# A change to a kernel

A Trainium2 kernel in raw Bass. Each change is traced through the code before it is run; then its result is given, and at the end why.

## The inputs

From the reference program:

~~~python
D_MODEL = 1024
BATCH = 1
SEQ = 1024
DEPTH = 2
DEC_BATCH = 8
DEC_SEQ = 8
PAST_LEN = 4096
PAGE_SIZE = 128
HEAD_DIM = 64
NSA_HEADS = 12
NSA_KV_HEADS = 2
NSA_GROUP = NSA_HEADS // NSA_KV_HEADS
NSA_WIDTH = NSA_HEADS * HEAD_DIM
NSA_KV_WIDTH = NSA_KV_HEADS * HEAD_DIM
CMP_BLOCK = 64
CMP_HIDDEN = 128
SLC_BLOCK = CMP_BLOCK
SLC_TOPN = 16
WINDOW = 512
Q_CHUNK = 64
FORCED_SCORE = 1e4
XATTN_HEADS = 4
XATTN_WIDTH = XATTN_HEADS * HEAD_DIM
N_MEM = 256
POOL_WINDOWS = (2, 4, 8, 16)
POOL_GROUPS = len(POOL_WINDOWS)
POOL_GROUP_DIM = 192
POOL_WIDTH = POOL_GROUPS * POOL_GROUP_DIM
POOL_STATE = max(POOL_WINDOWS) - 1
MIX_WIDTH = NSA_WIDTH + XATTN_WIDTH
NSA_IN_WIDTH = NSA_WIDTH + 6 * NSA_KV_WIDTH + 3 * NSA_HEADS + XATTN_WIDTH
POOL_IN_WIDTH = POOL_WIDTH + XATTN_WIDTH
D_FF = 2816
CONV_WIDTH = 3
REL_BUCKETS = 32
REL_MAX_DIST = 128
N_NSA_LAYERS = (DEPTH + 1) // 2
N_POOL_LAYERS = DEPTH // 2
EPS = 1e-6
NEG_INF = -1e30
kernel_name = 'nsa_pool_hybrid_decode_step'
~~~

The reference program's inputs, by name, type and shape:

~~~text
x_prompt: float32 [1, 1024, 1024]
x_sample: float32 [8, 8, 1024]
cache_nsa_kv: float32 [1, 320, 128, 4, 2, 64]
cache_nsa_win: float32 [1, 8, 512, 2, 2, 64]
cache_mem_kv: float32 [2, 8, 256, 2, 4, 64]
state_pool: float32 [1, 8, 15, 768]
state_ffn_conv: float32 [2, 8, 2, 5632]
page_table: int32 [8, 32]
mem_prompt: float32 [1, 256, 1024]
rel_bias: float32 [32, 12]
g_mix: float32 [2, 1024]
g_mem: float32 [2, 1024]
g_ffn: float32 [2, 1024]
w_in_nsa: float32 [1, 1024, 1828]
q_gain_nsa: float32 [1, 64]
k_gain_nsa: float32 [1, 64]
cmp_pos: float32 [1, 2, 64, 64]
cmp_w1: float32 [1, 2, 64, 64, 128]
cmp_b1: float32 [1, 2, 128]
cmp_w2: float32 [1, 2, 128, 64]
cmp_b2: float32 [1, 2, 64]
w_in_pool: float32 [1, 1024, 1024]
w_pool_grp: float32 [1, 4, 192, 192]
pool_scale: float32 [1, 768]
w_mem_kv: float32 [2, 1024, 512]
xq_gain: float32 [2, 64]
xk_gain: float32 [2, 64]
w_out: float32 [2, 1024, 1024]
w_up: float32 [2, 1024, 5632]
conv_w: float32 [2, 3, 5632]
conv_b: float32 [2, 5632]
w_down: float32 [2, 2816, 1024]
~~~

## The kernel

This version passes the check below. Parts that the changes do not touch are left out, as marked.

~~~python
from contextlib import ExitStack
import math
import numpy as np
import concourse.bass as bass
from concourse import mybir
F32 = mybir.dt.float32
F32R = mybir.dt.float32r
I32 = mybir.dt.int32
ALU = mybir.AluOpType
ACT = mybir.ActivationFunctionType
X = mybir.AxisListType.X
P = 128
# ... lines 13 to 17 left out
TE = SEQ + TS
T = TE + 4
# ... lines 20 to 24 left out
G, R = 2, 6
# ... lines 26 to 50 left out
NT = ((0, 512), (512, 512), (1024, T - 1024))
CUTS = 3
CUT = T // CUTS
Z_Q, Z_KS, Z_KW, Z_XQ, Z_KC, Z_VC, Z_VS, Z_VW, Z_GATE = 0, 6, 7, 8, 10, 11, 12, 13, 14
NZ = 15
NORMED = 10
WHOLE = NORMED + 2
# ... lines 58 to 81 left out
        self.nc, self.ctx, self.ins, self.outs = nc, ctx, ins, outs
        self.made, self.at = 0, {}
        self.sems_of, self.sems = None, []
        self.cleared = []
    def sb(self, ctx, name, shape, dtype=F32):
        self.made += 1
        t = ctx.enter_context(self.nc.sbuf_tensor(f"{name}_{self.made}", shape, dtype))
        self.at[t.name] = self.nc.sbuf_base - 4 * math.prod(shape[1:])
        return t
# ... lines 91 to 96 left out
    def sem(self, ctx, name):
        if self.sems_of is not ctx:
            self.sems_of, self.sems = ctx, []
            ctx.callback(self.retire, self.sems)
        self.made += 1
        self.sems.append(self.nc.alloc_semaphore(f"{name}_{self.made}"))
        return self.sems[-1]
# ... lines 104 to 120 left out
def bank_set(k, s):
    return k.ps[:, 3 * s:3 * s + 3, :].rearrange("p b n -> p (b n)")[:, 0:T]
# ... lines 123 to 159 left out
class Scaled:
    def __init__(self, k, ctx, x, out, gain, room, loaded=None):
# ... lines 162 to 172 left out
    def act(self, act, between=lambda i: None):
        for i in range(KC):
            if self.loaded and i % 2 == 0:
                act.wait_ge(self.loaded[i // 2], 16)
            act.activation(self.out[0][:, i, :], self.x[:, i, :], ACT.Copy, scale=self.gain[:, i:i + 1]).then_inc(self.rounded, 1)
# ... lines 178 to 183 left out
        for done, cols, src, after in ((self.tail_rooted, slice(SEQ, T), self.tail(), self.tail_summed),
# ... lines 185 to 188 left out
    def tail(self):
        return self.k.ps[:, 2, 0:T - SEQ]
    def body(self):
        return self.k.ps[:, 6:8, :].rearrange("p b n -> p (b n)")
    def dve(self, dve, between=lambda i: None):
        for i in range(KC):
            dve.wait_ge(self.rounded, i + 1)
            dve.scalar_tensor_tensor(out=self.out[1][:, i, :], in0=self.x[:, i, :], scalar=self.gain[:, i:i + 1],
                                     in1=self.out[0][:, i, :].bitcast(F32), op0=ALU.mult, op1=ALU.subtract).then_inc(self.split, 1)
# ... lines 198 to 210 left out
    def pe(self, pe):
        ones = self.k.cst["ones"][:, :]
        pe.wait_ge(self.added, KC)
        pe.matmul(self.tail(), ones, self.acc[:, SEQ:T], start=True, stop=True).then_inc(self.tail_summed, 1)
# ... lines 215 to 225 left out
class Split:
# ... lines 227 to 230 left out
    def act(self, act):
        for rows, i in self.chunks:
            act.activation(self.out[0][0:rows, i, :], self.src[0:rows, i, :], ACT.Copy).then_inc(self.rounded, 1)
    def dve(self, dve):
        for n, (rows, i) in enumerate(self.chunks):
            dve.wait_ge(self.rounded, n + 1)
            dve.tensor_tensor(self.out[1][0:rows, i, :], self.src[0:rows, i, :], self.out[0][0:rows, i, :].bitcast(F32),
                              ALU.subtract).then_inc(self.split, 1)
# ... lines 239 to 242 left out
class Weights:
    def __init__(self, k, ctx, name, cols, over=None):
# ... lines 245 to 263 left out
    def part(self, k, pool, t, j, s, cols):
# ... lines 265 to 269 left out
        pool.tensor_tensor(low, whole, high.bitcast(F32), ALU.subtract).then_inc(self.split, 1)
# ... lines 271 to 279 left out
        only = only or range(len(terms))
# ... lines 281 to 300 left out
def project(k, name, w, w_src, n, terms, make_tokens, read, following=(), late_load=None, next_w=None):
    cols = len(terms) * P
    with ExitStack() as ctx:
        taken = k.sem(ctx, name + "_taken")
# ... lines 305 to 340 left out
        def _(pe):
# ... lines 342 to 344 left out
            def multiply(m, j, s):
                ready = (lambda i: tokens.wait_chunk(pe, i)) if isinstance(m, int) and m == 0 else None
                pe.wait_ge(taken, m + 1)
# ... lines 348 to 353 left out
        def _(dve):
            dve.sem_inc(taken, 2)
            tokens.dve(dve)
            def take(m, j, s):
                w.wait_product(dve, m)
                read(dve, m, s).then_inc(taken, 1)
# ... lines 360 to 368 left out
def first_stage(k, ctx, w, x, x_loaded, parts, z, gain):
# ... lines 370 to 374 left out
    top = NZ * T // 8 * 8 - 2 * wide
# ... lines 376 to 419 left out
    taken = k.sem(ctx, "w_in0_taken")
# ... lines 421 to 466 left out
    def _(pool):
        w.start_pool(pool)
        for layer in range(2):
            pool.wait_ge(w_rounded, 2 * layer + 2)
            pool.tensor_tensor(w_low[layer][:, half(1), :], mem_w[:, half(1), :], w_high[layer][:, half(1), :].bitcast(F32),
                               ALU.subtract).then_inc(w_split[1], 1)
        pairs(pool, NZ, lambda m, j, s: w.part(k, pool, m, j, s, cols))
        tokens.wait_summed(pool)
        pool.memset(z[:, 0:NZ, TE:T], 0.0)
    @block.tensor
    def _(pe):
# ... lines 478 to 516 left out
        def multiply(m, j, s):
            ready = (lambda i: tokens.wait_chunk(pe, i)) if isinstance(m, int) and m == 0 else None
            pe.wait_ge(taken, m + 1)
# ... lines 520 to 523 left out
        def sums():
            pe.wait_ge(taken, 3)
# ... lines 526 to 529 left out
    def _(act):
# ... lines 531 to 534 left out
        def round_memory(layer, h):
            for i in range(h * HALF, (h + 1) * HALF):
                act.activation(mem_high[layer][:, i, :], mem[:, i, :], ACT.Copy, scale=c["g_mem"][:, layer, i:i + 1]).then_inc(mem_rounded, 1)
        def round_weights(layer, h):
            act.wait_ge(w_loaded[2 * layer + h], 16)
            act.activation(w_high[layer][:, half(h), :], mem_w[:, half(h), :], ACT.Copy).then_inc(w_rounded, 1)
# ... lines 541 to 575 left out
    def _(dve):
        def split_memory(layer, h):
            for i in range(h * HALF, (h + 1) * HALF):
                dve.wait_ge(mem_rounded, layer * KC + i + 1)
                dve.scalar_tensor_tensor(out=mem_low[layer][:, i, :], in0=mem[:, i, :], scalar=c["g_mem"][:, layer, i:i + 1],
                                         in1=mem_high[layer][:, i, :].bitcast(F32), op0=ALU.mult, op1=ALU.subtract).then_inc(mem_split, 1)
        def split_weights(layer):
            dve.wait_ge(w_rounded, 2 * layer + 1)
            dve.tensor_tensor(w_low[layer][:, half(0), :], mem_w[:, half(0), :], w_high[layer][:, half(0), :].bitcast(F32),
                              ALU.subtract).then_inc(w_split[0], 1)
# ... lines 586 to 599 left out
        dve.sem_inc(taken, 2)
# ... lines 601 to 606 left out
        dve.reciprocal(rms_token[:, :], rms_token[:, :])
        split_memory(1, 0)
        split_memory(1, 1)
        split_weights(1)
        dve.drain()
        scale(0)
        dve.wait_ge(w_split[1], 2)
        def between(i):
            if i == KC - 3:
                dve.wait_ge(row_ready, 1)
                dve.tensor_copy(row[:, :], row_bank).then_inc(row_copied, 1)
            if i == KC - 1:
                scale(1)
                finish(0)
        tokens.dve(dve, between)
        def take(m, j, s):
            w.wait_product(dve, m)
            for zm, r, banks in with_banks(k, s, z[:, m, :], tokens.rms):
                if isinstance(m, int) and m < 2:
                    last = dve.tensor_copy(zm, banks)
                else:
                    last = dve.tensor_tensor(zm, banks, r, ALU.mult)
            last.then_inc(taken, 1)
        def scale_first():
            finish(1)
            tokens.invert(dve)
            for m in range(2):
                dve.tensor_tensor(z[:, m, 0:TE], z[:, m, 0:TE], tokens.rms[:, 0:TE], ALU.mult)
        pairs(dve, NZ, take, scale_first)
    w.finish_stage(NZ, ())
def front(k, z, zs, spare, comp_k, comp_v, w1, gates):
    nc, c = k.nc, k.cst
    HN = 2 * NORMED
    OWN = NCP // 2
    QP = PAGES * 2 * G
    QO = OWN * 2 * G
    WIDE = QP + QO
    names = HEADS + COMPRESSION
    QB = 4
    units = [(m, a, cols) for m in range(NORMED) for a, cols in NT]
    SPREAD_IN = 15
    with ExitStack() as ctx:
        for name in names:
            c[name] = k.sb(ctx, name, CONSTANTS[name])
        row_len = 2 * L2 * G * 2
        rows = [spare[:, :, :].rearrange("p a n -> p (a n)")[:, 0:(PAGES + 1) * row_len].rearrange("p (a n) -> p a n", a=PAGES + 1),
# ... lines 653 to 661 stand in the diff
        sq, rms = (rows[0][:, 4 * x:4 * x + 4, :].rearrange("p a n -> p (a n)")[:, 0:B * NCS + NCP] for x in range(2))
        clamped = k.sem(ctx, "page_table_clamped")
        attention_loaded = k.sem(ctx, "attention_constants_loaded")
        gates_on = k.sem(ctx, "gates_sigmoid")
        gates_turned = k.sem(ctx, "gates_turned")
        gates_copied = k.sem(ctx, "gates_copied")
        near_loaded = k.sem(ctx, "near_bias_loaded")
        values_turned = k.sem(ctx, "values_turned")
        values_copied = k.sem(ctx, "values_copied")
        c_loaded = k.sem(ctx, "front_constants_loaded")
        heads_loaded = k.sem(ctx, "head_constants_loaded")
        tables = k.sem(ctx, "tables_ready")
        w_loaded = k.sem(ctx, "cmp_weights_loaded")
        rows_loaded = [k.sem(ctx, f"cmp_rows_loaded{s}") for s in range(2)]
        head_squared = k.sem(ctx, "head_squared")
        head_summed = k.sem(ctx, "head_summed")
        head_rooted = k.sem(ctx, "head_rooted")
        head_inverted = k.sem(ctx, "head_inverted")
# ... lines 680 to 685 stand in the diff
        hidden = k.sem(ctx, "cmp_hidden_summed")
        bias_ready = k.sem(ctx, "cmp_bias_ready")
        active = k.sem(ctx, "cmp_activated")
        mapped = k.sem(ctx, "cmp_mapped")
        finished = k.sem(ctx, "cmp_finished")
        own_moved = k.sem(ctx, "cmp_own_moved")
        own_written = k.sem(ctx, "cmp_own_written")
        squared = k.sem(ctx, "cmp_squared")
        summed = k.sem(ctx, "cmp_squares_summed")
        rooted = k.sem(ctx, "cmp_rooted")
        block = ctx.enter_context(nc.Block())
        head_sums = k.ps[0:HN, 4:4 + CUTS, 0:CUT]
        key_sums = k.ps[:, 4:6, :].rearrange("p b n -> p (b n)")[:, 0:B * NCS + NCP]
        def pages_of(b):
            return PAGES + (1 if b == 0 else OWN if b == B - 1 else 0)
        def hidden_bank(b, kv, cols):
            return k.ps[:, b % 2, kv * WIDE:kv * WIDE + cols]
        def mapped_keys(b, n):
            return k.ps[:, 2 + b % 2, 0:n]
        def mapped_values(b, n):
            return k.ps[0:n, 2 + b % 2, P:2 * P]
        def key_cols(b):
            return slice(b * NCS, b * NCS + (NCS if b < B else NCP))
        @block.sync
        def _(sp):
            for name in HEADS:
                sp.dma_start(c[name][:], k.ins[name]).then_inc(heads_loaded, 16)
            for kv in range(2):
                sp.dma_start(w1[:, kv, :, :], k.ins["cmp_w1"][:, kv, :, :]).then_inc(w_loaded, 16)
            for name in COMPRESSION:
                sp.dma_start(c[name][:], k.ins[name]).then_inc(c_loaded, 16)
            sp.wait_ge(clamped, 1)
            for b in range(B):
                if b >= 2:
                    sp.wait_ge(hidden, b - 1)
                load_some_pages(k, sp, mybir.EngineType.SP, b, 0, PAGES // 2, k.ins["cmp_pages"], rows[b % 2], rows_loaded[b % 2])
            for name in ATTENTION:
                sp.dma_start(c[name][:], k.ins[name]).then_inc(attention_loaded, 16)
            sp.wait_ge(hidden, B)
            load_near_bias(k, sp, near_loaded)
# ... lines 726 to 733 stand in the diff
            pool.wait_ge(attention_loaded, 16 * len(ATTENTION))
            pool.wait_ge(near_loaded, 16)
            pool.memset(k.block_bias, NEG)
            pool.drain()
            pool.tensor_tensor(k.edge_bias, k.near_bias[:, :, 0:1].broadcast_to([P, H, P]),
                               c["edge_mask"][:, :].rearrange("p (h n) -> p h n", h=1).broadcast_to([P, H, P]), ALU.add)
            pool.tensor_copy(k.block_bias[:, :, 14:18], k.near_bias[:, :, CB - 1:256:CB])
            pool.tensor_copy(k.block_bias[:, :, 0:14], k.near_bias[:, :, 0:1].broadcast_to([P, H, 14]))
            pool.drain().then_inc(tables, 1)
        @block.tensor
        def _(pe):
            pe.wait_ge(heads_loaded, 16 * len(HEADS))
            for m in range(NORMED):
                pe.wait_ge(head_squared, m + 1)
                for cut in range(CUTS):
                    last = pe.matmul(head_sums[:, cut, :], c["head_pick"][:, m, :], head_sq[:, m % 2, cut * CUT:(cut + 1) * CUT],
                                     start=m == 0, stop=m == NORMED - 1)
                last.then_inc(head_summed, 1)
            def spread_tile(m):
                for u in range(m * len(NT), (m + 1) * len(NT)):
                    _, a, cols = units[u]
                    if u >= 3:
                        pe.wait_ge(normed, u - 2)
                    for part in range(2):
                        last = pe.matmul(k.ps[:, 4 + u % 3, 0:cols], spread_w[:, m, :], rstd_parts[:, part, a:a + cols],
                                         start=part == 0, stop=part == 1)
                    last.then_inc(spread, 1)
            def hidden_layer(b, between=()):
                cols = pages_of(b) * 2 * G
                pe.wait_ge(rows_loaded[b % 2], (b // 2 + 1) * (16 * PAGES))
                if b >= 2:
                    pe.wait_ge(active, b - 1)
                todo = list(between)
                for kv in range(2):
                    for l2 in range(L2):
                        view = rows[b % 2][:, 0:pages_of(b), :].rearrange("p a (k l c) -> p k l a c", k=2, l=L2)[:, kv, l2, :, :]
                        last = pe.matmul(hidden_bank(b, kv, cols), w1[:, kv, l2, :], view, start=l2 == 0, stop=l2 == L2 - 1)
                        if todo and l2 % 12 == 11:
                            spread_tile(todo.pop(0))
                last.then_inc(hidden, 1)
                for m in todo:
                    spread_tile(m)
            def second(b):
                pe.wait_ge(active, min(b, B - 1) + 1)
                if b >= 2:
# ... lines 779 to 806 left out
            pe.wait_ge(w_loaded, 32)
            pe.wait_ge(pos_placed, 1)
            hidden_layer(0)
            pe.wait_ge(gates_on, 1)
            for t in range(QT):
                last = pe.transpose(k.ps[:, 2 + 5 * (t // 4), (t % 4) * P:(t % 4 + 1) * P], z[:, Z_GATE, t * P:(t + 1) * P], c["ident"][:, :])
            last.then_inc(gates_turned, 1)
            pe.wait_ge(spread_rounded, 1)
            for b in range(1, B):
                if b == 1:
                    pe.wait_ge(head_split, 1)
                if b == B - 1:
                    pe.wait_ge(own_written, 2 * G)
                hidden_layer(b, range((b - 1) * 5, b * 5) if b < 3 else ())
                if 3 <= b < 3 + 2 * G:
                    own_move(b - 3)
                if b == 1:
                    pe.wait_ge(gates_copied, 1)
                second(b - 1)
            turn_values(0)
            turn_values(1)
            second(B - 1)
            turn_values(2)
            turn_values(3)
            second(B)
            pe.wait_ge(squared, 1)
            for a, w in ((0, B * NCS), (B * NCS, NCP)):
                last = pe.matmul(key_sums[:, a:a + w], c["halves"][:, :], sq[:, a:a + w], start=True, stop=True)
            last.then_inc(summed, 1)
        @block.vector
        def _(dve):
            table = c["page_table"][:, :]
            dve.tensor_scalar(table, table, 0, k.n_pages - 1, ALU.max, ALU.min).then_inc(clamped, 1)
            dve.wait_ge(c_loaded, 16 * len(COMPRESSION))
            dve.tensor_copy(rows[0][:, PAGES, :].rearrange("p (n c) -> p n c", c=2 * G),
                            c["cmp_pos"][:, :, :].rearrange("p k (l o) -> p (k l) o", o=1).broadcast_to([P, 2 * L2, 2 * G])).then_inc(pos_placed, 1)
            dve.wait_ge(head_rooted, 1)
            dve.reciprocal(head_rstd, head_rstd).then_inc(head_inverted, 1)
            dve.wait_ge(hidden, 1)
            dve.tensor_tensor(bias[:, 0:2], k.ps[:, 0, 0:2 * WIDE].rearrange("p (k n) -> p k n", k=2)[:, :, QP],
                              c["cmp_b1"][:, :], ALU.add).then_inc(bias_ready, 1)
            dve.wait_ge(gates_turned, 1)
            for half in range(2):
                turned_gates = k.ps[:, 2 + 5 * half, :].rearrange("p (t n) -> p t n", t=QB)
                for branch, j in enumerate((1, 2, 0)):
                    last = dve.tensor_copy(gates[:, QB * half:QB * half + QB, :, :, branch].rearrange("p t r g -> p t g r"),
# ... lines 853 to 859 stand in the diff
                dve.scalar_tensor_tensor(out=z[:, m, a:a + cols], in0=z[:, m, a:a + cols], scalar=c["gains"][:, m:m + 1],
                                         in1=k.ps[:, 4 + u % 3, 0:cols], op0=ALU.mult, op1=ALU.mult).then_inc(normed, 1)
            def finish(b):
                n = NCS if b < B else NCP
                dve.wait_ge(mapped, b + 1)
                dve.tensor_scalar(kc[:, key_cols(b)], mapped_keys(b, n), c["cmp_b2k"][:, 0:1], None, ALU.add)
                dve.tensor_tensor(comp_v[0:n, b, :], mapped_values(b, n), c["cmp_b2v"][0:n, :], ALU.add).then_inc(finished, 1)
            for b in range(1, B):
                if b < 3:
                    for u in range((b - 1) * SPREAD_IN, b * SPREAD_IN):
                        scale(u)
                elif b < 3 + 2 * G:
                    kv, g = (b - 3) // G, (b - 3) % G
                    ov = rows[1][:, PAGES:PAGES + OWN, :].rearrange("p a (k l g c) -> p k g l a c", k=2, l=L2, g=G)[:, kv, g, :, :, :]
                    dve.wait_ge(own_moved, b - 2)
                    dve.tensor_copy(ov, k.ps[:, 7, :].rearrange("p (a c l) -> p l a c", l=L2, c=2)).then_inc(own_written, 1)
                finish(b - 1)
            def copy_values(i):
                dve.wait_ge(hidden, B)
                dve.wait_ge(values_turned, i + 1)
                dve.tensor_copy(k.vals[:, i // 2, 4 * (i % 2):4 * (i % 2) + 4, :],
                                k.ps[:, 6 + i % 2, :].rearrange("p (t n) -> p t n", t=4)).then_inc(values_copied, 1)
            copy_values(0)
            copy_values(1)
            finish(B - 1)
            finish(B)
            dve.drain()
            dve.tensor_tensor(sq[:, :], kc[:, :], kc[:, :], ALU.mult).then_inc(squared, 1)
            copy_values(2)
            copy_values(3)
            dve.wait_ge(rooted, 1)
            dve.reciprocal(rms[:, :], rms[:, :])
            dve.drain()
            for b in (slice(0, B), slice(B, B + 1)):
                n = NCS if b.start == 0 else NCP
                at = slice(0, B * NCS) if b.start == 0 else key_cols(B)
                dve.scalar_tensor_tensor(out=comp_k[:, b, 0:n], in0=kc[:, at].rearrange("p (b n) -> p b n", n=n), scalar=c["gains"][:, Z_KS:Z_KS + 1],
                                         in1=rms[:, at].rearrange("p (b n) -> p b n", n=n), op0=ALU.mult, op1=ALU.mult)
        @block.scalar
        def _(act):
            def load_half(b, a=PAGES // 2, e=PAGES):
                load_some_pages(k, act, mybir.EngineType.Activation, b, a, e, k.ins["cmp_pages"], rows[b % 2], rows_loaded[b % 2])
            for m in range(NORMED):
                if m >= 2:
                    act.wait_ge(head_summed, m - 1)
                act.activation(head_sq[:, m % 2, :], z[:, m, :], ACT.Square).then_inc(head_squared, 1)
                if m == 1:
                    act.wait_ge(clamped, 1)
                if 1 <= m <= 8:
                    at = PAGES // 2 + (m - 1) % 4 * 4
                    load_half((m - 1) // 4, at, at + 4)
            act.wait_ge(head_summed, NORMED)
# ... lines 912 to 918 stand in the diff
                act.wait_ge(hidden, b + 1)
                if b >= 2:
                    act.wait_ge(mapped, b - 1)
                for kv in range(2):
                    last = act.activation(hid[:, b % 2, kv, 0:cols].rearrange("p (g a c) -> p a g c", g=G, c=2),
                                          hidden_bank(b, kv, cols).rearrange("p (a g c) -> p a g c", g=G, c=2), ACT.Gelu_apprx_tanh, bias=bias[:, kv:kv + 1])
                last.then_inc(active, 1)
                if b + 2 < B:
                    load_half(b + 2)
            act.wait_ge(summed, 1)
            act.activation(rms[:, :], key_sums, ACT.Sqrt, bias=c["norm_bias"][:, Z_KS:Z_KS + 1],
                           scale=c["norm_scale"][:, Z_KS:Z_KS + 1]).then_inc(rooted, 1)
def prompt_attention(k, z, gates, area, comp_k, comp_v, mix):
    nc, c = k.nc, k.cst
    WK = WINDOW + P
    CUTW = 3 * P
    NEAR = 2 * P
    SMALL = 4 * P
    RING = 3
    PERIODS = [(i, x) for i in range(R) for x in range(QT // 2)]
# ... lines 939 to 944 stand in the diff
        sel_small = k.sb(ctx, "logits_selected_small", [P, RING, G, SMALL])
        win_small = k.sb(ctx, "logits_window_small", [P, RING, G, SMALL])
        sel_large = k.sb(ctx, "logits_selected_large", [P, RING - 1, G, SEQ])
        win_large = k.sb(ctx, "logits_window_large", [P, RING - 1, G, WK])
        lc = k.sb(ctx, "logits_blocks", [P, 2 * RING, G, NCP])
        mx = k.sb(ctx, "maxima", [P, 2 * RING, G * 3, 3])
        nmx = k.sb(ctx, "negated_maxima", [P, 2 * RING, G * 3])
        sums = k.sb(ctx, "sums", [P, 2 * RING, G * 3])
        coef = k.sb(ctx, "coefficients", [P, 2 * RING, G * 3])
        pt = k.sb(ctx, "probs_turned", [P, 4, 512])
        third = z[:, Z_KC:Z_GATE, :].rearrange("p a n -> p (a n)")
        third_sel = third[:, 0:G * SEQ].rearrange("p (g n) -> p g n", g=G)
        third_win = third[:, G * SEQ:G * (SEQ + WK)].rearrange("p (g n) -> p g n", g=G)
        rows_stored = k.sem(ctx, "rows_stored")
        stored = k.sem(ctx, "windows_stored")
        tails_loaded = k.sem(ctx, "bias_tails_loaded")
        scored = k.sem(ctx, "scored")
        taken = k.sem(ctx, "scores_taken")
        biased = k.sem(ctx, "biased")
        exped = k.sem(ctx, "exped")
        scaled = k.sem(ctx, "probs_scaled")
        turned = k.sem(ctx, "turned")
        copied = k.sem(ctx, "turned_copied")
        valued = k.sem(ctx, "valued")
        placed = k.sem(ctx, "outputs_placed")
        block = ctx.enter_context(nc.Block())
        def slot(u):
            return u // 2 % RING * 2 + u % 2
        def selected(u):
            s = u // 2 % RING
            if u % 2 == 0:
                return sel_small[:, s, :, :]
            return sel_large[:, s, :, :] if s < RING - 1 else third_sel
        def window(u):
            s = u // 2 % RING
            if u % 2 == 0:
                return win_small[:, s, :, :]
            return win_large[:, s, :, :] if s < RING - 1 else third_win
        def widths(u):
            w = (units[u][1] + 1) * P
            return w, w if u % 2 == 0 else WK
        def group_list(u):
            t = units[u][1]
            first = 0 if u % 2 == 0 else t - 4
            every = [("s", y * P, y) for y in range(t + 1)]
            every += [("w", (y - first) * P, y) for y in range(first, t + 1)]
            every += [("c", 0, 0)]
            return [(u, every[y:y + 2]) for y in range(0, len(every), 2)]
        groups, ends = [], []
        for u in range(UN):
            groups += group_list(u)
            ends.append(len(groups))
        NGR = len(groups)
        NB = -(-NGR // 2)
        places = {}
        starts = [0] + [2 * ((ends[2 * p + 1] - 1) // 2) - 1 for p in range(NP)]
        for f in range(AHEAD, PHASES):
            places.setdefault(f - AHEAD, []).append((1, f))
        starts[0] = PHASES - AHEAD
        for p in range(NP - 2):
# ... lines 1005 to 1017 stand in the diff
            for q in range(L):
                sp.dma_start(k.row_tail[q:ROWS:L, :], k.row_dram[0, :, P - 1 - q:P - 1 - q + TAIL]).then_inc(tails_loaded, 16)
                sp.dma_start(k.row_far[q:ROWS:L, :], k.row_dram[0, :, 0:2]).then_inc(tails_loaded, 16)
            for dst, src in ((k.outs["win_k"][:, :, 0:WINDOW - L], k.ins["win_k"][:, :, L:WINDOW]),
                             (k.outs["win_v"][:, 0:WINDOW - L, :], k.ins["win_v"][:, L:WINDOW, :])):
                sp.dma_start(dst, src).then_inc(stored, 16)
            sp.wait_ge(stored, 2 * 16)
        @block.gpsimd
        def _(pool):
            pool.memset(mix[:, :, TE:T], 0.0)
        @block.tensor
        def _(pe):
# ... lines 1030 to 1037 stand in the diff
                t, keys = ((large, [(Z_KW, first, first + CUTW)]), (small, [(Z_KS, 0, (small + 1) * P)]),
                           (small, [(Z_KW, 0, (small + 1) * P)]), (large, [(Z_KS, 0, wl - 512)]),
                           (large, [(Z_KS, wl - 512, wl)]), (large, [(Z_KW, first + CUTW, first + WK)]))[f]
                for tile, a, e in keys:
                    for g in range(G):
                        d = group_rows(g)
                        last = pe.matmul(bank(at, g)[:, 0:e - a], z[d, i, t * P:(t + 1) * P], z[d, tile, a:e], start=True, stop=True)
                if f in (0, 5):
                    n, t = (CUTW, small) if f == 0 else (WK - CUTW, large)
                    for g in range(G):
                        d = group_rows(g)
                        last = pe.matmul(bank(at, g)[:, n:n + NCP], z[d, i, t * P:(t + 1) * P], comp_k[d, B, 0:NCP], start=True, stop=True)
                last.then_inc(scored, 1)
            def turn(a):
                if a >= NGR:
                    return
# ... lines 1054 to 1061 stand in the diff
                        at_col = (2 * y + g) * P
                        last = pe.transpose(turned_bank(a)[0:w, at_col:at_col + P], src[:, g, col:col + w], c["ident"][:, :])
                last.then_inc(turned, 1)
            def values(a):
                if a >= NGR:
                    return
                u, group = groups[a]
                pe.wait_ge(copied, a + 1)
                first = a == 0 or groups[a - 1][0] != u
                if first and u >= 2:
                    pe.wait_ge(placed, u - 1)
                for y, (what, _, tile) in enumerate(group):
                    for g in range(G):
                        d = group_rows(g)
                        w, v = {"s": (P, k.vals[:, 0, tile, d]), "w": (P, k.vals[:, 1, tile, d]), "c": (NCP, comp_v[0:NCP, B, d])}[what]
                        last = pe.matmul(out(u)[d, :], v, pt[0:w, a % 4, (2 * y + g) * P:(2 * y + g + 1) * P],
                                         start=first and y == 0, stop=what == "c")
                if group[-1][0] == "c":
                    last.then_inc(valued, 1)
            for p, f in [(0, f) for f in range(PHASES)] + [(1, f) for f in range(AHEAD)]:
                score(p, f)
            for j in range(-1, NB):
                if j >= 0:
                    for p, f in places.get(2 * j, ()):
                        score(p, f)
                turn(2 * j + 2)
                turn(2 * j + 3)
                if j >= 0:
                    for p, f in places.get(2 * j + 1, ()):
                        score(p, f)
                    values(2 * j)
                    values(2 * j + 1)
        @block.vector
        def _(dve):
            dve.memset(mx[:], LOWEST)
            dve.drain()
            def near(h):
                return k.near_bias[:, h, :]
            def far(h, n):
                return k.near_bias[:, h, 0:1].broadcast_to([P, n])
            def take(dst, src, bias, u, which, x):
                return dve.tensor_tensor_reduce(dst, src, bias, 1.0, LOWEST, ALU.add, ALU.max, mx[:, slot(u), which, x:x + 1])
            def causal(u, at, dst, g, branch):
                w = widths(u)[0]
                n = min(w, NEAR)
                h = units[u][0] + g * R
# ... lines 1108 to 1123 left out
            def phase(p, f):
# ... lines 1125 to 1135 left out
                for g in range(G):
# ... lines 1137 to 1154 left out
                    last.then_inc(taken, 1)
# ... lines 1156 to 1205 left out
        def _(act):
# ... lines 1207 to 1225 left out
            def copy(a):
# ... lines 1227 to 1229 left out
                for rows, first, end in ((P, 0, full), (NCP, full, len(group) * 2 * P)):
                    if first < end:
                        last = act.activation(pt[0:rows, a % 4, first:end], turned_bank(a)[0:rows, first:end], ACT.Copy)
                last.then_inc(copied, 1)
            def place(u):
                i, t = units[u]
                act.wait_ge(valued, u + 1)
                act.activation(mix[:, i, t * P:(t + 1) * P], out(u), ACT.Copy).then_inc(placed, 1)
# ... lines 1238 to 1282 left out
def sample_attention(k, octx, zs, comp_k, comp_v, mix, past, spare, past_spare, first, following):
# ... lines 1284 to 1296 left out
    with ExitStack() as ctx:
# ... lines 1298 to 1351 left out
        taken = k.sem(ctx, "scores_taken")
# ... lines 1353 to 1358 left out
        copied = [k.sem(ctx, f"turned_copied{x}") for x in range(2)]
# ... lines 1360 to 1387 left out
        def _(pe):
# ... lines 1389 to 1424 left out
            def score(b, u):
                s = b % BUFFERS
                at = b * NS + u
                if at >= 3:
                    pe.wait_ge(taken, at - 2)
# ... lines 1430 to 1433 left out
            def turn(b, n):
# ... lines 1435 to 1439 left out
                pe.wait_ge(copied[at % 2], at // 2) if at >= 2 else None
# ... lines 1441 to 1444 left out
            def values(b, n):
# ... lines 1446 to 1449 left out
                pe.wait_ge(copied[at % 2], at // 2 + 1)
# ... lines 1451 to 1488 left out
        def copy(eng, b, n):
# ... lines 1490 to 1493 left out
            for rows, a, e in ((P, 0, full), (L, full, len(group))):
                if a < e:
                    dst = pt[0:rows, at % 3, a:e, :]
                    src = k.ps[0:rows, 4 + at % 2, a * ROWS:e * ROWS].rearrange("p (a n) -> p a n", a=e - a)
                    last = eng.activation(dst, src, ACT.Copy) if eng is nc.scalar else eng.tensor_copy(dst, src)
            last.then_inc(copied[at % 2], 1)
        @block.scalar
        def _(act):
# ... lines 1502 to 1504 left out
            for x in range(4):
                last = act.activation(newv[:, 2 * x:2 * x + 2, :, :], k.ps[0:L, 4 + x, :].rearrange("p (b v n) -> p b v n", b=2, v=2), ACT.Copy)
            last.then_inc(newv_copied, 1)
            act.wait_ge(blocks_turned, 1)
            for x in range(2):
                last = act.activation(lct[:, 4 * x:4 * x + 4, :], k.ps[0:NCS, 3 * x, 0:4 * ROWS].rearrange("p (b n) -> p b n", b=4), ACT.Copy)
# ... lines 1511 to 1541 left out
        def _(dve):
# ... lines 1543 to 1558 left out
            dve.tensor_tensor(lc[:, :, :], lc[:, :, :], mm[:, :].rearrange("p (b o) -> p b o", o=1).broadcast_to([ROWS, B, NCS]),
                              ALU.subtract).then_inc(blocks_lowered, 1)
# ... lines 1561 to 1600 left out
            def take(b, u):
# ... lines 1602 to 1604 left out
                if u == 0:
                    dve.tensor_tensor_reduce(lw[0:ROWS, b % 2, 0:WINDOW], bank, k.row_window[:, 0:WINDOW], 1.0, LOWEST, ALU.add, ALU.max,
                                             lw[0:ROWS, b % 2, WIN:WIN + 1]).then_inc(taken, 1)
# ... lines 1608 to 1619 left out
                last.then_inc(taken, 1)
# ... lines 1621 to 1665 left out
def memory_attention(k, layer, xq, mix_out, past=None, ahead=0, reload=None):
# ... lines 1667 to 1669 left out
    with ExitStack() as ctx:
# ... lines 1671 to 1836 left out
        def _(act):
            def place(n):
                act.wait_ge(back, n + 1)
                if n < QT:
                    last = act.activation(mix_out[:, :, n * P:(n + 1) * P], k.ps[:, BACK, 0:2 * P].rearrange("p (c n) -> p c n", c=2), ACT.Copy)
                else:
                    for h in range(XH):
# ... lines 1844 to 1846 left out
                        last = act.activation(samples(mix_out[rows, h // 2, :])[:, b0:b0 + NB4, :], src, ACT.Copy)
# ... lines 1848 to 1860 left out
            def copy_second(n):
# ... lines 1862 to 1866 left out
                act.activation(pt[:, 2 * (n % 2) + 1, :], k.ps[:, 5, :], ACT.Copy).then_inc(second_copied, 1)
# ... lines 1868 to 1876 left out
def pooled_input(k, w, w_src, x, x_saved, mix, xn, following):
# ... lines 1878 to 1884 left out
    HR = 4
    cols = KC * P
    head = (CUTS - 1) * CUT
    with ExitStack() as ctx:
# ... lines 1889 to 1891 left out
        spread_w = k.sb(ctx, "query_spread", [HR, 2, P])
        high = k.sb(ctx, "pooled_high", [P, NPC // 2, T], F32R)
        low = k.sb(ctx, "pooled_low", [P, NPC // 2, T], F32R)
# ... lines 1895 to 1897 left out
        at = [0]
# ... lines 1899 to 1903 left out
        held = [in_spare(T) for _ in range(2)]
# ... lines 1905 to 1917 left out
        taken = k.sem(ctx, "banks_taken")
# ... lines 1919 to 1943 left out
        def _(sp):
# ... lines 1945 to 1948 left out
            sp.dma_start(spread_w[:], k.ins["head_spread"][0:HR, 0:2, :]).then_inc(loaded, 16)
# ... lines 1950 to 1960 left out
        def _(pool):
            w.start_pool(pool)
            pool.memset(mix[:, 3, TE:T], 0.0)
            for t in range(w.parted, NTILES):
                w.part(k, pool, t, t // 2, t % 2, cols)
                if t == 2:
                    pool.wait_ge(x_saved, 16 * KC)
                    tokens.wait_read(pool)
                    for n in range(2):
                        pool.memset(ext[n][:, 0:PST], 0.0)
                        pool.memset(held[n][:, TE:T], 0.0)
                    pool.drain().then_inc(zeroed, 1)
                    tokens.wait_summed(pool)
                    pool.memset(mix[:, NPC:NPC + 2, TE:T], 0.0)
                if t == NTILES - 2:
# ... lines 1976 to 1978 left out
                    pool.tensor_tensor(wl[:], raw, wh[:].bitcast(F32), ALU.subtract).then_inc(weights_split, 1)
            w.part_next(k, pool, NTILES, following)
        @block.tensor
        def _(pe):
            w.start_pe(pe)
            def tile(t):
                if t >= 2:
                    pe.wait_ge(taken, t - 1)
                w.multiply(pe, t, t % 2, terms, cut_set(k, t % 2), (lambda i: tokens.wait_chunk(pe, i)) if t == 0 else None)
            def group(n):
# ... lines 1989 to 1991 left out
                if n < 2:
                    pe.wait_ge(taken, NTILES - 1 + n)
# ... lines 1994 to 2009 left out
            def head_spread(u):
# ... lines 2011 to 2014 left out
                pe.matmul(k.ps[:, 6 + (u + 1) % 2, 0:CUT], spread_w[:, m, :], rstd[:, piece(x_)], start=True, stop=True).then_inc(spread, 1)
            tile(0)
            tile(1)
            pe.wait_ge(taken, 1)
# ... lines 2019 to 2031 left out
            head_spread(0)
            head_spread(1)
            group(4)
            head_spread(2)
            head_spread(3)
            head_spread(4)
            head_spread(5)
            group(5)
        @block.vector
        def _(dve):
# ... lines 2042 to 2049 left out
            def take(n):
# ... lines 2051 to 2054 left out
                last.then_inc(taken, 1)
                dve.drain().then_inc(placed, 1)
            def lower(n):
                ph, pl = parts_of(n)
                dve.wait_ge(rounded, n + 1)
                dve.tensor_tensor(pl, pooled[n], ph.bitcast(F32), ALU.subtract).then_inc(split, 1)
            def sums(n):
# ... lines 2062 to 2079 left out
                dve.scalar_tensor_tensor(out=pooled[n][:, 0:SEQ], in0=cp[:, PST:EP], scalar=share, in1=ep[:, PST:EP],
                                         op0=ALU.mult, op1=ALU.subtract)
                dve.scalar_tensor_tensor(out=samples(pooled[n]), in0=cs[:, :, PST:ES], scalar=share, in1=es[:, :, PST:ES],
                                         op0=ALU.mult, op1=ALU.subtract)
                dve.drain().then_inc(done, 1)
            dve.wait_ge(zeroed, 1)
            for n in range(2):
# ... lines 2087 to 2089 left out
                last.then_inc(taken, 1)
# ... lines 2091 to 2096 left out
            def query(m):
# ... lines 2098 to 2100 left out
                last.then_inc(taken, 1)
# ... lines 2102 to 2115 left out
            for u in range(2 * CUTS):
# ... lines 2117 to 2119 left out
                dve.scalar_tensor_tensor(out=q, in0=q, scalar=c["gains"][:, NORMED + m:NORMED + m + 1],
                                         in1=k.ps[:, 6 + (u + 1) % 2, 0:CUT], op0=ALU.mult, op1=ALU.mult).then_inc(normed, 1)
        @block.scalar
        def _(act):
# ... lines 2124 to 2126 left out
            def round_high(n):
                act.wait_ge(done, n + 1)
                act.activation(parts_of(n)[0], pooled[n], ACT.Copy).then_inc(rounded, 1)
            def out(n):
                m = order[n]
                act.wait_ge(multiplied, n + 1)
                act.activation(in_cuts(mix[:, m, :]), cut_set(k, n % 2), ACT.Copy, scale=c["pool_scale"][:, m:m + 1]).then_inc(scaled, 1)
            def square(m, sq):
                act.wait_ge(taken, NPC + m + 1)
                act.activation(sq[:, 0:T], mix[:, NPC + m, :], ACT.Square).then_inc(squared, 1)
# ... lines 2137 to 2140 left out
            for n, ch in enumerate(order):
# ... lines 2142 to 2144 left out
                act.activation(es[:, :, 0:PST], state[:, ch, :].rearrange("p (b n) -> p b n", b=B), ACT.Copy).then_inc(state_placed, 1)
                act.wait_ge(placed, n + 1)
                act.wait_ge(state_placed, n + 1)
                act.activation(tails[:, ch, 0:PST], ep[:, SEQ:EP], ACT.Copy)
                act.activation(tails[:, ch, PST:].rearrange("p (b n) -> p b n", b=B), es[:, :, L:ES], ACT.Copy).then_inc(tailed, 1)
# ... lines 2150 to 2168 left out
def conv_ffn(k, layer, w, xn, x, following=(), result=None, saved=None):
# ... lines 2170 to 2178 left out
    with ExitStack() as ctx:
# ... lines 2180 to 2182 left out
        gh = k.sb(ctx, "gated_high", [P, most, T], F32R)
        gl = k.sb(ctx, "gated_low", [P, most, T], F32R)
        tails = k.sb(ctx, "conv_tails", [P, 2 * FC, 2 * (1 + B)])
        ext = k.sb(ctx, "conv_ext", [P, 2, W])
        y = k.sb(ctx, "conv_out", [P, 2, T])
        taken = k.sem(ctx, "banks_taken")
# ... lines 2189 to 2197 left out
        rms = k.sb(ctx, "ffn_rms", [P, T])
# ... lines 2199 to 2216 left out
        def _(sp):
# ... lines 2218 to 2231 left out
            if result is not None:
                for m in range(KC):
                    sp.wait_ge(taken, ALL - KC + m + 3)
# ... lines 2235 to 2250 left out
        def _(pe):
            w.start_pe(pe)
            def up_step(p, m, base):
                for av in range(2):
                    t = m * 2 + (base + av)
                    pe.wait_ge(taken, t + 1)
                    ready = (lambda i: norm.wait_chunk(pe, i)) if isinstance(t, int) and t == 0 else None
                    w.multiply(pe, t, av, [(P, h, l) for h, l in up], cut_set(k, av), ready)
            def down_step(p, m, n):
                pe.wait_ge(finished, starts[p] + n + 1)
                for s in range(2):
                    t = m * 2 + (down_base(p) + s)
                    pe.wait_ge(taken, t + 1)
                    w.multiply(pe, t, s, [(P, gh[:, i, :], gl[:, i, :]) for i in range(n)], cut_set(k, s))
            def sums():
                pe.wait_ge(taken, 3)
                norm.pe(pe)
            def last_down(p, n):
                for only in (range(0, n - 1), range(n - 1, n)):
                    pe.wait_ge(finished, starts[p] + only[-1] + 2)
                    for s in range(2):
                        t = down_base(p) + s
                        pe.wait_ge(taken, t + 1)
# ... lines 2274 to 2278 left out
        def _(act):
            norm.act(act)
            act.wait_ge(constants_loaded, 16 * len(CONVOLUTION))
            def up_step(p, m, base):
# ... lines 2283 to 2296 left out
                act.activation(gh[:, bass.ds(m, 1), :].rearrange("p a n -> p (a n)"), y[:, 1, :], ACT.Copy).then_inc(rounded, 1)
            stream(act, up_step, lambda p, m, n: None)
        @block.vector
        def _(dve):
            dve.sem_inc(taken, 2)
# ... lines 2302 to 2313 left out
            def first_products():
                for av in range(2):
# ... lines 2316 to 2318 left out
                    last.then_inc(taken, 1)
# ... lines 2320 to 2324 left out
            def take(t, av):
# ... lines 2326 to 2328 left out
                last.then_inc(taken, 1)
# ... lines 2330 to 2360 left out
            def finish(p, m):
# ... lines 2362 to 2364 left out
                dve.tensor_tensor(low, y[:, 1, :], high, ALU.subtract).then_inc(finished, 1)
# ... lines 2366 to 2368 left out
            for p, n in enumerate(PARTS):
# ... lines 2370 to 2374 left out
                with dve.Fori(0, KC // 2) as m:
                    for s in range(2):
# ... lines 2377 to 2379 left out
                        last.then_inc(taken, 1)
# ... lines 2381 to 2384 left out
CONSTANTS = dict(
# ... lines 2386 to 2389 left out
    head_pick=[P, NORMED, 2 * NORMED], head_spread=[2 * NORMED, NORMED, P], head_scale=[2 * NORMED, 2], head_bias=[2 * NORMED, 2],
    relx=[BUCKETS + 1, H], gains=[P, NORMED + 2], xk_gain=[P, 2], g_mix=[P, 2, KC], g_mem=[P, 2, KC],
# ... lines 2392 to 2400 left out
HEADS = ["head_pick", "head_spread", "head_scale", "head_bias"]
# ... lines 2402 to 2405 left out
def decoder(nc, ins, outs, n_pages):
    with ExitStack() as ctx:
        k = Kernel(nc, ctx, ins, outs)
        k.n_pages = n_pages
        k.ps = ctx.enter_context(nc.psum_tensor("banks", [P, 8, 512], F32))
# ... lines 2411 to 2414 left out
        k.x_dram = nc.dram_tensor("tokens_scratch", [P, KC, T], F32, kind="Internal").ap()
        k.row_dram = nc.dram_tensor("bias_row_scratch", [P, H, RW], F32, kind="Internal").ap()
        k.row_stored = ctx.enter_context(nc.semaphore("bias_row_stored"))
        x = k.sb(ctx, "x", [P, KC, T])
# ... lines 2419 to 2422 left out
        def two_parts(octx, name, n):
            return tuple(k.sb(octx, name + x, [P, n, T], F32R) for x in ("_high", "_low"))
# ... lines 2425 to 2440 left out
        with ExitStack() as l0:
# ... lines 2442 to 2452 left out
            z = k.sb(lz, "z", [P, NZ, T])
# ... lines 2454 to 2472 left out
        with ExitStack() as l1:
            mix = k.sb(l1, "mixed", [P, NPC + 2, T])
# ... lines 2475 to 2489 left out
    at = np.concatenate([g * PG + np.arange(P) for g in groups] + [g * PG + np.arange(P, PG) for g in groups])
    return at, np.array(POOLW)[at // PG]
def shape_constants():
# ... lines 2493 to 2518 left out
    pick = np.zeros((P, NORMED, 2 * NORMED), f)
    for m in range(NORMED):
# ... lines 2521 to 2523 left out
    out["head_spread"] = pick.transpose(2, 1, 0).copy()
    out["head_scale"] = np.stack([np.repeat(scale[:NORMED], 2), np.full(2 * NORMED, scale[0])], 1).astype(f)
    out["head_bias"] = np.stack([np.repeat(bias[:NORMED], 2), np.full(2 * NORMED, bias[0])], 1).astype(f)
# ... lines 2527 to 2531 left out
    widths = pool_channels()[1].reshape(NPC, P).T
# ... lines 2533 to 2536 left out
def lay_out(a):
# ... lines 2538 to 2546 left out
    d["x"] = con(np.pad(x, ((0, T - TE), (0, 0))).T.reshape(KC, P, T))
    d["mem"] = con(a["mem_prompt"][0].T.reshape(KC, P, NMEM))
# ... lines 2549 to 2572 left out
    d["xk_gain"] = con(twice(a["xk_gain"]).T)
# ... lines 2574 to 2577 left out
    d["cmp_b1"] = con(a["cmp_b1"][0].T)
# ... lines 2579 to 2581 left out
    d["pool_scale"] = a["pool_scale"][0][pch].reshape(NPC, P).T
# ... lines 2583 to 2608 left out
_OUTS = dict(y=[P, KC, T], rows=[P, Z_GATE - Z_KS, T], win_k=[B, P, WINDOW], win_v=[B, WINDOW, P],
             mem_k=[2, P, 2, NMEM], mem_v=[2, P, 2, 2 * P], pool=[P, NPC, PST * (1 + B)],
             conv=[2, P, 2 * FC, 2 * (1 + B)])
def kernel(**inputs):
# ... lines 2613 to 2622 left out
    y = o["y"].transpose(2, 1, 0).reshape(T, D_MODEL)
    y_prompt, y_sample = y[None, :SEQ], y[SEQ:TE].reshape(B, L, D_MODEL)
    at = {s: c - Z_KS for s, c in enumerate((Z_KC, Z_VC, Z_KS, Z_VS, Z_KW, Z_VW))}
    rows = np.stack([o["rows"][:, at[s], :].T.reshape(T, G, HD) for s in range(6)], 1)
# ... lines 2627 to 2640 left out
~~~

## The check

Each version is built for the chip and then run in the instruction-level simulator with its race detector on. The run must end, and the outputs must be finite and agree with the reference within bounds. A version can fail by a data race, a semaphore race, a deadlock, NaN or inf, wrong values, a read of memory that it has not written, or a refusal by the build. The simulator fills memory that was never written with NaN and refuses most reads of bytes that still belong to an earlier tile.

## Change 1, to the kernel above

~~~diff
--- before.py
+++ after.py
@@ -653,9 +653,9 @@
                 k.sb(ctx, "cmp_rows", [P, PAGES + OWN, row_len])[:, :, :]]
         with ExitStack() as until_summed:
             head_sq = k.sb(until_summed, "head_squares", [P, 2, T])
-        rstd_parts = k.sb(ctx, "rstd_parts", [HN, 2, T], F32R)
+        rstd_parts = k.sb(ctx, "rstd_parts", [P, 2, T], F32R)
         head_rstd = comp_v[:, :, :].rearrange("p b n -> p (b n)")[0:HN, 0:T]
-        spread_w = k.sb(ctx, "spread_weights", [HN, NORMED, P], F32R)
+        spread_w = k.sb(ctx, "spread_weights", [P, NORMED, P], F32R)
         bias = k.sb(ctx, "cmp_bias", [P, 2])
         hid = k.sb(ctx, "cmp_hidden", [P, 2, 2, WIDE])
         kc = k.sb(ctx, "cmp_keys", [P, B * NCS + NCP])
@@ -680,6 +680,7 @@
         head_rounded = k.sem(ctx, "head_rounded")
         head_split = k.sem(ctx, "head_split")
         spread_rounded = k.sem(ctx, "spread_rounded")
+        parts_cleared = k.sem(ctx, "rstd_parts_cleared")
         spread = k.sem(ctx, "head_spread")
         normed = k.sem(ctx, "head_normed")
         pos_placed = k.sem(ctx, "cmp_pos_placed")
@@ -726,8 +727,13 @@
             sp.wait_ge(tables, 1)
         @block.gpsimd
         def _(pool):
+            pool.memset(spread_w[:, :, :].bitcast(F32), 0.0)
+            pool.drain()
             pool.wait_ge(heads_loaded, 16 * len(HEADS))
-            pool.tensor_copy(spread_w[:, :, :], c["head_spread"][:, :, :]).then_inc(spread_rounded, 1)
+            pool.tensor_copy(spread_w[0:HN, :, :], c["head_spread"][:, :, :]).then_inc(spread_rounded, 1)
+            pool.wait_ge(head_summed, NORMED)
+            pool.memset(rstd_parts[:, :, :].bitcast(F32), 0.0)
+            pool.drain().then_inc(parts_cleared, 1)
             pool.wait_ge(gates_on, 1)
             pool.wait_ge(normed, NORMED * len(NT))
             pool.tensor_copy(zs[:, 0:NZ, :], z[:, :, SEQ:TE])
@@ -853,7 +859,7 @@
                                            turned_gates[:, :, 32 * j:32 * j + H].rearrange("p t (g r) -> p t g r", g=G))
             last.then_inc(gates_copied, 1)
             dve.wait_ge(head_rounded, 1)
-            dve.tensor_tensor(rstd_parts[:, 1, :], head_rstd, rstd_parts[:, 0, :].bitcast(F32), ALU.subtract).then_inc(head_split, 1)
+            dve.tensor_tensor(rstd_parts[0:HN, 1, :], head_rstd, rstd_parts[0:HN, 0, :].bitcast(F32), ALU.subtract).then_inc(head_split, 1)
             def scale(u):
                 m, a, cols = units[u]
                 dve.wait_ge(spread, u + 1)
@@ -912,7 +918,8 @@
             act.activation(in_cuts(head_rstd), head_sums, ACT.Sqrt, bias=c["head_bias"][:, 0:1], scale=c["head_scale"][:, 0:1]).then_inc(head_rooted, 1)
             act.activation(z[:, Z_GATE, :], z[:, Z_GATE, :], ACT.Sigmoid).then_inc(gates_on, 1)
             act.wait_ge(head_inverted, 1)
-            act.activation(rstd_parts[:, 0, :], head_rstd, ACT.Copy).then_inc(head_rounded, 1)
+            act.wait_ge(parts_cleared, 1)
+            act.activation(rstd_parts[0:HN, 0, :], head_rstd, ACT.Copy).then_inc(head_rounded, 1)
             act.wait_ge(bias_ready, 1)
             for b in range(B):
                 cols = QP if b < B - 1 else WIDE
@@ -939,6 +946,7 @@
     NP = len(PERIODS)
     PHASES = 6
     AHEAD = 3
+    SB, TB = 4, 2
     units = [(i, t) for i, x in PERIODS for t in (x, QT - 1 - x)]
     UN = len(units)
     with ExitStack() as ctx:
@@ -1005,13 +1013,13 @@
             for f in range(PHASES):
                 places.setdefault(starts[p] + f * (starts[p + 1] - starts[p]) // PHASES, []).append((p + 2, f))
         def bank(f, g):
-            return k.ps[:, (G * f + g) % 3, :]
+            return k.ps[:, (G * f + g) % SB, :]
         def group_rows(g):
             return slice(g * HD, (g + 1) * HD)
         def out(u):
             return k.ps[:, 6 + u % 2, 0:P]
         def turned_bank(a):
-            return k.ps[:, 3 + a % 3, :]
+            return k.ps[:, SB + a % TB, :]
         @block.sync
         def _(sp):
             sp.dma_start(k.outs["rows"], z[:, Z_KS:Z_GATE, :]).then_inc(rows_stored, 16)
@@ -1030,8 +1038,8 @@
             def score(p, f):
                 i, x = PERIODS[p]
                 at = p * PHASES + f
-                if at >= 1:
-                    pe.wait_ge(taken, G * at - 1)
+                if at >= SB // G:
+                    pe.wait_ge(taken, G * (at - SB // G + 1))
                 small, large = x, QT - 1 - x
                 wl = (large + 1) * P
                 first = (large - 4) * P
@@ -1054,8 +1062,8 @@
                 u, group = groups[a]
                 if a == 0 or groups[a - 1][0] != u:
                     pe.wait_ge(scaled, u + 1)
-                if a >= 3:
-                    pe.wait_ge(copied, a - 2)
+                if a >= TB:
+                    pe.wait_ge(copied, a - TB + 1)
                 for y, (what, col, _) in enumerate(group):
                     src, w = {"s": (selected(u), P), "w": (window(u), P), "c": (lc[:, slot(u), :, :], NCP)}[what]
                     for g in range(G):
~~~

### Trace

**Step 1. Hunks in order.**
- `rstd_parts` and `spread_w` go from HN = 20 partitions to P = 128. Bytes per partition stay the same.
- A new semaphore `parts_cleared` is added in `front`.
- The gpsimd block gains a memset of `spread_w`, a drain, a copy narrowed to `0:HN`, a wait `head_summed >= NORMED`, a memset of `rstd_parts`, and a drain that increments `parts_cleared`.
- The DVE subtraction into `rstd_parts` is narrowed to `0:HN`.
- ACT waits for `parts_cleared` and writes `rstd_parts[0:HN, 0, :]`.
- In `prompt_attention`, `SB, TB = 4, 2`. Score banks change from `% 3` to `% SB`, and turned banks from `3 + a % 3` to `SB + a % TB`. The waits on `taken` and `copied` change to match.

**Step 2. Does the wider shape cost space or move tiles?** SBUF tiles reserve their free bytes on all 128 partitions whatever shape[0] is. `[P, 2, T]` and `[HN, 2, T]` both take 2*T*4 bytes, with T = 1092. No address moves and no space sum is needed.

**Step 3. What lies under `rstd_parts`?** `head_sq` is allocated in `until_summed`, whose `with` closes before `rstd_parts` is made. Both are 2*T floats, so they share an address. A memset over 128 partitions would therefore destroy squares that PE still reads. Pool runs `pool.wait_ge(head_summed, NORMED)` first. PE increments `head_summed` on the last matmul of each m, so value 10 means that all matmuls on `head_sq` are complete. The ACT squares were awaited by those matmuls through `head_squared`. The wait covers both the readers and the writers.

**Step 4. Is `spread_w` memset too early?** It follows the 2*T floats of `rstd_parts`, so it lies past `head_sq`. The memset begins at block start, where the old copy first waited for `heads_loaded`. A DMA of the earlier stage still reading those bytes would be the danger. The visible old order put only a load of constants between block entry and the write. The earlier stage's allocations and final waits are left out, so nothing printed shows a conflict.

**Step 5. Pool against itself on `spread_w`.** The memset covers rows 0:128 and the copy rewrites 0:20. `pool.drain()` stands between them, so the writes are ordered even across the Q7 cores. `spread_rounded` is incremented by the copy, after the drained memset, so PE's `pe.wait_ge(spread_rounded, 1)` covers all rows.

**Step 6. Rows 20..127 of `rstd_parts`.** The matmul reads `rstd_parts[:, part, a:a+cols]` with K = 128. The chain is: pool drain, `parts_cleared`, ACT wait and write of part 0, `head_rounded`, DVE write of part 1, `head_split`, PE wait at b = 1. The first `spread_tile` runs inside `hidden_layer(1)`, after that wait. Both parts are cleared over all T columns. Rows 20..127 give 0*0 = 0, so the sums equal the old ones and no NaN byte is read.

**Step 7. Are the new operands legal?** A Pool memset of SBUF through `.bitcast(F32)` touches no PSUM. The DVE and ACT operands start at partition 0. Moving widths are 512, 512 and 68, within one bank. A question remains about a float32r matmul operand whose bytes were partly produced by a float32 memset. Zero is exact in either form, so values are unaffected. The Trainium skill does not say that a builder refuses this, and no printed line does.

**Step 8. Can `front` deadlock?** Pool now waits for `head_summed` 10 before `gates_on`. PE produces 10 from `heads_loaded` and `head_squared` only. ACT's squares need `head_summed` m-1 and `clamped`, neither of which comes from Pool. ACT then increments `gates_on` before it waits for `parts_cleared`, and Pool reaches that without any later event. PE meets `head_split` after `spread_rounded`, which Pool issues first. There is no cycle.

**Step 9. Bank map in attention.** Score uses banks 0..3, turned 4..5 and out 6..7. The sets are disjoint and total 8. As the Trainium skill's PSUM page asks, protection must be by bank × quadrant (by bank is the simple version), not by address.

**Step 10. Score waits.** Phase `at` uses banks 2at%4 and (2at+1)%4.
- at = 0 uses 0 and 1, and at = 1 uses 2 and 3, both without a wait.
- at = 2 reuses 0 and 1. The wait is 2*(2-2+1) = 2, so both takes of phase 0 are done.
- at = 7 uses 2 and 3, last held by phase 5, whose takes bring `taken` to 12. The wait is 2*(7-1) = 12.

The final phase follows the same rule. The old wait 2at-1 for three banks equals one `taken` per (phase, g): entry 2at+1 needs entry 2at-2 finished. The two formulas agree on the increment rate. This wait is looser than before, so it adds no cycle. DVE's own bank operands are left out.

**Step 11. Turn waits.** Group a uses bank 4 + a%2.
- a = 0 and 1 have no wait on `copied`.
- a = 2 waits for copied >= 1, which is copy(0).
- a = 3 waits for copied >= 2, and a = 10 waits for 9, which is copy(8).

Each wait names exactly the former holder of the bank. ACT copies in group order and increments once per copy, so no other increment can meet the wait.

**Step 12. `pt` has four slots; is its reuse still held?** copy(a) writes `a % 4`, which values(a-4) read. PE issues turn(2j+2) after values(2j-2), and turn(2j+3) after values(2j-1), with matmuls completing in program order. A completed turn(a) therefore implies values(a-4) is over, if copy waits for `turned`, whose line is left out. The change does not alter PE's order.

**Step 13. Does the tighter `copied` wait close a cycle?** turn(2j+3) now needs copy(2j+1), where it needed copy(2j) before. PE issues values(2j) only after turn(2j+3). Suppose ACT ran place(u), with the last group of u equal to 2j, between copy(2j) and copy(2j+1). Then `act.wait_ge(valued, u + 1)` would wait for values(2j), PE would wait for copy(2j+1), and both would stop. If ACT copies in pairs and places afterwards, copy(2j+1) needs only turn(2j+1), issued one round earlier, and all proceeds. An exp between the two copies that needs a score from `places.get(2j + 1)` would stop in the same way. ACT's main loop is left out. PE's own lines pair groups as 2j and 2j+1, and `values` needs `placed` only for u-2, so nothing printed forces an early place. The question stays open, with no cycle shown.

**Step 14. Start of the loop.** j = -1 issues turn(0) and turn(1) with no wait on `copied`. j = 0 issues turn(2), needing copy(0), and turn(3), needing copy(1). Both copies depend on turns already issued. The last rounds return at `a >= NGR`.

**Step 15. Weighing.** No printed line shows a fault. The riskiest new access is the 128-row memset of `rstd_parts` over the former `head_sq`, closed by `pool.wait_ge(head_summed, NORMED)` and, for the readers, by `parts_cleared`. What remains is a deadlock through ACT's unseen order of copies and places, then a builder check on float32r producers. The forecast is a pass.

Verdict before the run: it passes the check (chance of passing: 73 in 100).

### Result

The version passed the check. It also gave the right result on a Trainium2 chip.

## Why change 1 passed

A near version failed with a data race:

~~~text
RaceCondition: Single-core race (core 0)
WRITE(rstd_parts_90) without proper synchronization with prior op WRITE(head_squares_89) which is Activation instruction #48, but this WRITE is only synchronized with Activation instructions through #47.
Prior Instruction I-2952 : ACT Activation out=[dt.float32@head_squares_89_set:[[2184, 128], [1, 1092]]] in=[dt.float32@z_28_set:[[16380, 128], [1, 1092]], 0, 1, 0] func=ActivationFunctionType.Square  update:S[head_squared_109]++1
Current Instruction I-2046 :  PL Memset out=[dt.float32@rstd_parts_90_set:[[2184, 128], [1, 2184]]] mode=Const constant=0 
~~~

From that version to this one:

~~~diff
--- before.py
+++ after.py
@@ -728,10 +728,11 @@
         @block.gpsimd
         def _(pool):
-            pool.memset(rstd_parts[:, :, :].bitcast(F32), 0.0)
-            pool.drain().then_inc(parts_cleared, 1)
             pool.memset(spread_w[:, :, :].bitcast(F32), 0.0)
             pool.drain()
             pool.wait_ge(heads_loaded, 16 * len(HEADS))
             pool.tensor_copy(spread_w[0:HN, :, :], c["head_spread"][:, :, :]).then_inc(spread_rounded, 1)
+            pool.wait_ge(head_summed, NORMED)
+            pool.memset(rstd_parts[:, :, :].bitcast(F32), 0.0)
+            pool.drain().then_inc(parts_cleared, 1)
             pool.wait_ge(gates_on, 1)
             pool.wait_ge(normed, NORMED * len(NT))
~~~

`head_sq` is allocated in `until_summed`, which closes before `rstd_parts` is made. Both hold 2*1092 floats per partition, so `rstd_parts` likely takes the same bytes, and the message pairs the two names. A Pool memset of all 128 partitions would then overwrite squares that ACT writes and PE still reads.

The near version opened the Pool block with that memset and waited for nothing first. Its run reports `WRITE(rstd_parts_90)`, a Pool Memset of 2184 floats, against the ACT Square writing `head_squares_89`.

In this version `pool.wait_ge(head_summed, NORMED)` stands before the memset. PE increments `head_summed` once for each of the ten m, on the last of three matmuls, and each m first waits for `head_squared`. At ten, every Square and every matmul on those bytes is complete; PE matmuls complete in program order. The message names only the ACT write; a clash with the PE reads is likely but not reported.

On the other side, `pool.drain().then_inc(parts_cleared, 1)` and `act.wait_ge(parts_cleared, 1)` keep the clear ahead of the new values.

The rule is that a tile on freed bytes may be written only after the old tile's last users are complete. It comes from the code's allocation order and the message.

The trace in hindsight. Step 3 decided it: it found the shared address and closed it with `pool.wait_ge(head_summed, NORMED)`, the wait whose absence the near run punished. Recounted: phase 7 waits for 2*(7-2+1) = 12, group 10 for 10-2+1 = 9, and the last width is 1092-1024 = 68. The pass settles for the checker the doubts of steps 4 (earlier users of `spread_w`), 7 (float32 memset under a float32r operand) and 13 (a cycle through ACT's order of copies and places). Steps 4, 12 and 13 rested on left-out lines, and step 7 on silence of the pages. The separate chip run also gave the right result.

To carry over. When a change makes another engine clear a tile allocated on bytes that an earlier scope freed but the same block still uses under the old tile's name, check that this engine first waits on a count reached only after the old tile's last writers and readers, and that the new writers wait for the clear.
